# A change to a kernel

A Trainium2 kernel in raw Bass for eight cores. Each change is traced through the code before it is run; then its result is given, and at the end why.

## The inputs

From the reference program:

~~~python
D_MODEL = 2048
BATCH = 4
SEQ = 2048
DEPTH = 1
DEC_BATCH = 128
DEC_SEQ = 8
PAST_LEN = 16384
POOL_WINDOWS = (2, 4, 8, 16)
POOL_GROUPS = 4
POOL_GROUP_WIDTH = D_MODEL // 8
POOL_WIDTH = POOL_GROUPS * POOL_GROUP_WIDTH
POOL_BUF = 15
MLSTM_HEADS = 4
MLSTM_HEAD_DIM = D_MODEL // 4
MLSTM_WIDTH = MLSTM_HEADS * MLSTM_HEAD_DIM
MLSTM_CHUNK = 128
MEM_TOKENS = 256
MEM_HEADS = 4
MEM_HEAD_DIM = D_MODEL // 8
MEM_WIDTH = MEM_HEADS * MEM_HEAD_DIM
EPS = 1e-6
IN_SIZES = (POOL_WIDTH, POOL_WIDTH,
            MLSTM_WIDTH, MLSTM_WIDTH, MLSTM_WIDTH, MLSTM_WIDTH, MLSTM_WIDTH, MLSTM_HEADS, MLSTM_HEADS,
            MEM_WIDTH, MEM_WIDTH,
            D_MODEL, D_MODEL, D_MODEL)
N_IN = sum(IN_SIZES)
def setup_inputs(seed: int = 0) -> dict:
    key = jax.random.key(seed)
    ks = jax.random.split(key, 24)
    f32 = jnp.float32
    nrm = lambda k, s, sc=1.0: jax.random.normal(k, s, f32) * sc
    Dp, Db = DEPTH, DEC_BATCH
    return {
        "x_prompt": nrm(ks[0], (BATCH, SEQ, D_MODEL)),
        "x_sample": nrm(ks[1], (DEC_BATCH, DEC_SEQ, D_MODEL)),
        "state_pool": nrm(ks[2], (Dp, Db, POOL_BUF, POOL_WIDTH)),
        "state_mlstm_C": nrm(ks[3], (Dp, Db, MLSTM_HEADS, MLSTM_HEAD_DIM, MLSTM_HEAD_DIM)),
        "state_mlstm_n": nrm(ks[4], (Dp, Db, MLSTM_HEADS, MLSTM_HEAD_DIM)),
        "state_mlstm_m": nrm(ks[5], (Dp, Db, MLSTM_HEADS)),
        "cache_mem_k": nrm(ks[6], (Dp, Db, MEM_TOKENS, MEM_HEADS, MEM_HEAD_DIM)),
        "cache_mem_v": nrm(ks[7], (Dp, Db, MEM_TOKENS, MEM_HEADS, MEM_HEAD_DIM)),
        "mem_prompt": nrm(ks[8], (BATCH, MEM_TOKENS, D_MODEL)),
        "g_pre": 1.0 + nrm(ks[9], (Dp, D_MODEL), 0.1),
        "g_post": 1.0 + nrm(ks[10], (Dp, D_MODEL), 0.1),
        "w_in": nrm(ks[11], (Dp, D_MODEL, N_IN), D_MODEL ** -0.5),
        "b_mlstm_i": nrm(ks[12], (Dp, MLSTM_HEADS), 0.1),
        "b_mlstm_f": jnp.linspace(3.0, 6.0, MLSTM_HEADS, dtype=f32)[None, :] + nrm(ks[13], (Dp, MLSTM_HEADS), 0.1),
        "w_pool_grp": nrm(ks[14], (Dp, POOL_GROUPS, POOL_GROUP_WIDTH, POOL_GROUP_WIDTH), POOL_GROUP_WIDTH ** -0.5),
        "pool_scale": 1.0 + nrm(ks[15], (Dp, POOL_WIDTH), 0.1),
        "g_mem": 1.0 + nrm(ks[16], (Dp, D_MODEL), 0.1),
        "w_mem_kv": nrm(ks[17], (Dp, D_MODEL, 2 * MEM_WIDTH), D_MODEL ** -0.5),
        "w_br_pool": nrm(ks[18], (Dp, POOL_WIDTH, D_MODEL), POOL_WIDTH ** -0.5),
        "w_br_mlstm": nrm(ks[19], (Dp, MLSTM_WIDTH, D_MODEL), MLSTM_WIDTH ** -0.5),
        "w_br_mem": nrm(ks[20], (Dp, MEM_WIDTH, D_MODEL), MEM_WIDTH ** -0.5),
        "w_out": nrm(ks[21], (Dp, D_MODEL, D_MODEL), D_MODEL ** -0.5),
    }
~~~

## The kernel

This version passes the check below. Parts that the changes do not touch are left out, as marked.

~~~python
import numpy as np
from contextlib import ExitStack
import concourse.bass as bass
import concourse.mybir as mybir
from concourse.bass_utils import run_bass_kernel_spmd
F32 = mybir.dt.float32
BF16 = mybir.dt.bfloat16
AF = mybir.ActivationFunctionType
ALU = mybir.AluOpType
AX = mybir.AxisListType
D = 2048
KC = 16
NT = 9
NPF = 8
NG = 3
TG = 384
NIN = 20488
NCH = 17
OFF = dict(pv=0, pz=1024, q=2048, k=4096, v=6144, o=8192, z=10240, ig=12288, cq=12296, cz=13320,
           ga=14344, gb=16392, gc=18440)
EPS = 1e-6
SC = 512.0 ** -0.5
HEAD_BLOCKS = ("k", "v", "q", "o", "z")
W_IN_BLOCKS = [(n, c) for n, k in (("pv", 2), ("pz", 2), ("q", 4), ("k", 4), ("v", 4), ("o", 4), ("z", 4), ("cq", 2), ("cz", 2),
                                   ("ga", 4), ("gb", 4), ("gc", 4)) for c in range(k)]
BRANCHES = (("wbp", 0, 8, "ga"), ("wbm", 8, 16, "gb"), ("wbc", 24, 8, "gc"))
def front_steps():
    s = [("stats", 0), ("stats", 1)]
    fill = []
    for t in range(12):
        s += [("norm", t), ("stats", t + 2)]
        if t in (2, 5, 8):
            fill += [("cq", (t - 2) // 3, dc) for dc in range(8)]
        s += fill[0:3]
        fill = fill[3:]
    s += fill + [("kv", 0), ("kv", 1), ("norm", 12), ("stats", 14), ("kv", 2), ("gate", 0), ("kv", 3), ("norm", 13),
                 ("stats", 15), ("gate", 7), ("wscale",)]
    after = {(0, 1): [("gate", 1)], (0, 3): [("norm", 14), ("stats", 16)], (0, 5): [("gate", 2)], (0, 7): [("norm", 15), ("stats", 17)],
             (1, 0): [("gate", 3)], (1, 2): [("norm", 16), ("stats", 18)], (1, 4): [("gate", 4), ("norm", 17)], (1, 6): [("gate", 5)],
             (1, 7): [("norm", 18)], (1, 8): [("gate", 6), ("cqx",)]}
    for c in range(2):
        s.append(("prev", c))
        for i in range(NT):
            s.append(("proj", "pv", c, i))
            s += after.get((c, i), [])
    for c in range(2):
        for i in range(NT):
            n = c * 9 + i
            s.append(("proj", "pz", c, i))
            if c == 0:
                s.append(("gate", 8 + i))
            elif i % 2 == 0:
                s.append(("chain", i // 2))
            if n >= 2:
                s.append(("K", n - 2))
    return s
# ... lines 57 to 133 left out
def build():
    nc = bass.Bass("TRN2", target_bir_lowering=False)
    def di(n, s):
        return nc.dram_tensor(n, list(s), F32, kind="ExternalInput").ap()
    def do(n, s):
        return nc.dram_tensor(n, list(s), F32, kind="ExternalOutput").ap()
# ... lines 140 to 155 left out
    hps = nc.dram_tensor("hps", [NPF, 128, KC * 128], BF16).ap()
    yin = nc.dram_tensor("yin", [NT, 128, 32 * 128], BF16).ap()
    with ExitStack() as es:
        def sem(n):
            return es.enter_context(nc.semaphore(n))
        def sems(n, k):
            return [es.enter_context(nc.semaphore("%s%d" % (n, i))) for i in range(k)]
        def alloc(stack, n, s, d):
            return stack.enter_context(nc.sbuf_tensor("s_" + n, list(s), d))
        def sb(n, s, d):
            return alloc(es, n, s, d)
        hT = sb("hT", [128, KC, NT * 128], BF16)
        W = [sb("W%d" % i, [128, KC, 512], BF16) for i in range(2)]
        gbc = sb("gbc", [128, 2048], F32)
        Cst = gbc[:].rearrange("p (a b) -> p a b", a=4)
        nst = sb("nst", [128, 4], F32); nb = [sb("nb%d" % i, [128, 4], BF16) for i in range(2)]
        identf = sb("identf", [128, 128], F32); identb = sb("identb", [128, 128], BF16)
        uf = sb("uf", [128, 128], F32); ub = sb("ub", [128, 128], F32)
        of_ = sb("of", [128, 128], F32); ob = sb("ob", [128, 128], F32)
        rowm = sb("rowm", [128, 16], F32); rowmb = sb("rowmb", [128, 16], BF16); sel8 = sb("sel8", [128, 16], F32)
        selc = sb("selc", [128, 1], F32); onesb = sb("onesb", [128, 1], BF16)
        wg = sb("wg", [128, KC, 8], BF16); bifbc = sb("bifbc", [128, 8], F32)
        st = sb("st", [128, 3, 8], F32)
        G = sb("G", [128, NCH, 8], F32); lf = sb("lf", [128, NCH, 4], F32); t1 = sb("t1", [128, NCH, 4], F32)
        ball = sb("ball", [128, NCH, 4], F32); blast = sb("blast", [128, NCH, 4], F32); aall = sb("aall", [128, NCH, 4], F32)
# ... lines 181 to 185 left out
        small = sb("small", [128, 16], F32)
        msum = sb("msum", [128, NT, 4], F32); st_o = sb("st_o", [128, 3, 4], F32)
        low = ExitStack()
        band = alloc(low, "band", [128, 16, 128], BF16); bandb = alloc(low, "bandb", [120, 8, 128], BF16)
        wpg = alloc(low, "wpg", [128, 8, 256], BF16)
        R3 = alloc(low, "R3", [128, 4, NT + 1, 512], BF16)
        R3f = R3[:].rearrange("p a b c -> p (a b c)")
        memhT = R3f[:, 0:4096].rearrange("p (b c) -> p b c", c=256)
        Wx = R3f[:, 4096:12288].rearrange("p (k n) -> p k n", n=512)
        psbc = R3f[:, 12288:14336].bitcast(F32)
        gmb = R3f[:, 15360:19456].bitcast(F32)
        mid = ExitStack()
        KTp = alloc(mid, "KTp", [128, 8, 256], BF16); Vp = alloc(mid, "Vp", [128, 2, 1024], BF16)
        cqT = alloc(mid, "cqT", [128, 8, NT * 128], BF16)
        mx4 = alloc(mid, "mx4", [128, 4, 16], F32)
        one = ExitStack()
        xt = [alloc(one, "xt%d" % i, [128, D], F32) for i in range(2)]
        hn = [alloc(one, "hn%d" % i, [128, D], BF16) for i in range(2)]
        sqj = alloc(one, "sqj", [128, D], BF16)
        hp = [alloc(one, "hp%d" % i, [128, D], BF16) for i in range(2)]
        hp7 = alloc(one, "hp7", [128, D], BF16)
        kvf = [alloc(one, "kvf%d" % i, [128, 512], F32)[:] for i in range(2)]
        kvf += [R3[:, 3 - i, 8:10, :].rearrange("p a b -> p (a b)").bitcast(F32) for i in range(2)]
        one.close()
        two = ExitStack()
        KV = [alloc(two, "KV%d" % i, [128, 2048], BF16) for i in range(4)]
        bufb = alloc(two, "bufb", [120, 2, 1024], BF16)
        pT = [alloc(two, "pT%d" % i, [128, 1024], BF16) for i in range(2)]
        yat = [alloc(two, "yat%d" % i, [128, 1024], BF16) for i in range(2)]
        yfp = [alloc(two, "yfp%d" % i, [128, 1024], BF16) for i in range(2)]
        ea = [alloc(two, "ea%d" % i, [128, 1024], BF16) for i in range(2)]
        aTt = [alloc(two, "aTt%d" % i, [128, 1024], BF16) for i in range(2)]
        ot = alloc(two, "ot", [128, 1024], BF16)
        yfc = [alloc(two, "yfc%d" % i, [128, 1024], BF16) for i in range(2)]
        two.close()
        qx = gbc[:].bitcast(BF16).rearrange("p (c j t) -> p c j t", c=8, j=16)
        mid.close()
        hds = ExitStack()
        qT = R3f[:, 0:4 * NT * 128].rearrange("p (k t) -> p k t", k=4)
# ... lines 225 to 238 left out
        PT = band[:, 0:8, :]
# ... lines 240 to 248 left out
        MG = alloc(end, "MG", [128, 4, NT * 128], F32)
        bs = [alloc(end, "bs%d" % i, [128, TG], BF16) for i in range(4)]
        bt2 = [alloc(end, "bt2%d" % i, [128, TG], F32) for i in range(2)]
        xr = [yt2[i].bitcast(F32)[:, 0:D] for i in range(2)]
        og = [MG[:, i, 0:1024] for i in range(2)]
        osq = MG[:, 2, 0:256].bitcast(BF16)
        end.close()
        ps = [es.enter_context(nc.psum_tensor("ps%d" % i, [128, 512], F32)) for i in range(8)]
        psb = [p.bitcast(BF16) for p in ps]
        s_full = sems("full", 8); s_drn = sems("drn", 8)
        s_csp = sem("const_sp"); s_cpl = sem("const_pool"); s_gbc = sem("gbc"); s_gbm = sem("gbm")
        s_id = sem("ident"); s_W = sems("w", 5)
        s_xt = sems("xt", 2); s_sq = sem("sq"); s_std = sem("std"); s_rs = sem("rs"); s_hn = sem("hn")
        s_hps = sems("hps", 2); s_hp7 = sem("hp7"); s_qx = sem("qx"); s_kv = sems("kv", 4); s_kvu = sem("kv_used")
        s_kvo = sems("kvo", 4); s_pvo = sems("pvo", 4)
        s_ones = sem("ones"); s_wpg = sem("wpg"); s_buf = sem("bufb")
        s_yp = sems("yp", 2); s_yc = sems("yc", 2); s_ym = sems("ym", 2); s_ys = sem("ys")
        s_mx = sem("mx"); s_rc = sem("recip")
        s_g = sem("gates"); s_m0 = sem("m0"); s_m0s = sem("m0s"); s_mo = sem("m_out")
        s_hl = sems("hpl", 4); s_cb = sem("cb"); s_nb = sem("nb"); s_rr = sem("rr"); s_oz = sem("oz"); s_qs = sem("qs")
        s_c0l = sems("c0l", 2); s_c0s = sems("c0s", 2); s_c0b = sem("c0b"); s_kj = sem("kj")
        s_fnum = sem("fnum"); s_n0 = sem("n0"); s_rs2 = sem("rs2"); s_rrs = sem("rrs")
        s_nso = sem("ns_out"); s_npo = sem("np_out"); s_cpo = sem("cp_out")
        s_yt = sems("yt", 2); s_mg = sem("mg"); s_xr = sems("xr", 2); s_osq = sem("osq"); s_ors = sem("ors"); s_og = sem("og")
        s_ost = sem("ost"); s_yo = sems("y_out", 2); s_ps0 = sem("pool_out")
        fills = [0] * 8
        drains = [0] * 8
        use = {}
        def full(key):
            return s_full[use[key][0]], use[key][1]
        def drained(key):
            return s_drn[use[key][0]], use[key][2]
        def drained_once(key):
            return s_drn[use[key][0]], use[key][2] - 1
        def bank(key):
            return use[key][0]
# ... lines 285 to 305 left out
        def w_source(k):
            n, c = k
            if n in ("kv", "out"):
                return dict(kv=w_kv, out=w_out)[n][c], KC
            if n in ("wbp", "wbm", "wbc"):
                return dict(wbp=wbp, wbm=wbm, wbc=wbc)[n][c], 16 if n == "wbm" else 8
            return w_in[W_IN_BLOCKS.index((n, c))], KC
        def w_tile(k):
            return Wx if wslot[k] == 4 else W[wslot[k]][:]
        def norm_rows(t):
            if t < 9:
                return xm[t * 128:(t + 1) * 128, :]
            if t == 9:
                return xp[7 * 128:8 * 128, :]
            if t < 12:
                return memx[(t - 10) * 128:(t - 9) * 128, :]
            return xp[(t - 12) * 128:(t - 11) * 128, :]
        def norm_dst(t, half):
            if t < 9:
                return hT[:, half * 8:(half + 1) * 8, t * 128:(t + 1) * 128]
            if t in (10, 11):
                return memhT[:, half * 8:(half + 1) * 8, (t - 10) * 128:(t - 9) * 128]
            return (hp7 if t == 9 else hp[t % 2])[:, half * 1024:(half + 1) * 1024].rearrange("p (k t) -> p k t", k=8)
        def hp_free(t):
            return [(s_hps[t % 2], 16 * ((t - 12) // 2)), full(("gate", t - 14))] if t >= 14 else []
        def kv_used(n):
            return full(("ssc", 1)) if n == 15 else (s_kvu, n + 1 if n < 15 else n)
        def branch_groups():
            return [((db * 3 + bi) * NG + tg, db, bi, tg) for db in range(4) for bi in range(3) for tg in range(NG)]
        def out_steps():
            return [(i, cb) for cb in range(4) for i in range(2)] + [(i, cb) for i in range(2, NT) for cb in range(4)]
        def add_count(db, bi, tg, dc):
            return db * 24 + (bi - 1) * 12 + tg * 4 + dc + 1
        def yt_tiles(u, nk):
            return yt2[u % 2][:, 0:NG * nk * 128].rearrange("p (i k t) -> p i k t", i=NG, t=128)
        def soft(i):
            return mx4[:, 3 if i == 8 else i % 3, :]
        def ot_cols(i, c0, n):
            return R3[:, 2 + c0 // 512, 9, c0 % 512:c0 % 512 + n] if i % 2 else ot[:, c0:c0 + n]
        def head_cols(hh):
            return slice(hh * 256, (hh + 1) * 256)
        def si(h):
            return 8 + h % 2
        with nc.Block() as block:
            @block.tensor
            def _(pe):
                ring = {"p": 0, "q": 0, "p3": 0, "e": 0}
                def nxt(kind, n, base=0):
                    b = base + ring[kind]
                    ring[kind] = (ring[kind] + 1) % n
                    return b
                def take(key, b, outs=1, fill=1):
                    assert key not in use
                    if drains[b]:
                        pe.wait_ge(s_drn[b], drains[b])
                    fills[b] += fill
                    drains[b] += outs
                    use[key] = (b, fills[b], drains[b])
                    return b
                def group(out, lhs, rhs):
                    ins = None
                    for n in range(len(lhs)):
                        ins = pe.matmul(out, lhsT=lhs[n], rhs=rhs[n], start=(n == 0), stop=(n == len(lhs) - 1))
                    return ins
                def flip(b, srcs, bf=True):
                    ins = None
                    c = 0
                    for a in srcs:
                        ins = pe.transpose(out=(psb[b] if bf else ps[b])[0:a.shape[1], c:c + a.shape[0]], in_=a,
                                           identity=(identb if bf else identf)[0:a.shape[0], 0:a.shape[0]])
                        c += a.shape[0]
                    return ins
                def norm(t):
                    pe.wait_ge(s_hn, t + 1)
                    for half in range(2):
                        b = take(("norm", t, half), nxt("q", 2, 4))
                        flip(b, [hn[t % 2][:, (half * 8 + k) * 128:(half * 8 + k + 1) * 128] for k in range(8)]).then_inc(s_full[b], 1)
                def h_tile(i):
                    return [hT[:, k, i * 128:(i + 1) * 128] for k in range(KC)]
                def proj(key, i, wk, outs=1):
                    if i == 0:
                        pe.wait_ge(s_W[wslot[wk]], wcount[wk])
                    b = take(key, nxt("p", 4), outs)
                    group(ps[b][:], h_tile(i), [W[wslot[wk]][:, k, :] for k in range(KC)]).then_inc(s_full[b], 1)
                    wlast[wk] = key
                def cq(tg, dc):
                    wk = ("cq", dc // 4)
                    if tg == 0 and dc % 4 == 0:
                        pe.wait_ge(s_W[wslot[wk]], wcount[wk])
                    if dc == 0:
                        for half in range(2):
                            pe.wait_ge(*drained(("norm", tg * 3 + 2, half)))
                    b = take(("cq", tg, dc), nxt("p", 4))
                    c0 = (dc % 4) * 128
                    group(ps[b][:, 0:TG], [W[wslot[wk]][:, k, c0:c0 + 128] for k in range(KC)],
                          [hT[:, k, tg * TG:(tg + 1) * TG] for k in range(KC)]).then_inc(s_full[b], 1)
                    wlast[wk] = ("cq", tg, dc)
# ... lines 403 to 522 left out
                def mix_grp(i):
                    if i == 0:
                        pe.wait_ge(s_wpg, 1)
                    for hb in range(2):
                        pe.wait_ge(*drained(("band", i, hb)))
                        b = take(("grp", i, hb), nxt("p", 4))
                        for gg in range(2):
                            g = hb * 2 + gg
                            for ci in range(2):
                                ins = pe.matmul(ps[b][:, gg * 256:(gg + 1) * 256], lhsT=pT[i % 2][:, (g * 2 + ci) * 128:(g * 2 + ci + 1) * 128],
                                                rhs=wpg[:, g * 2 + ci, :], start=(ci == 0), stop=(ci == 1))
                        ins.then_inc(s_full[b], 1)
                def mix_sc(i):
                    if i == 0:
                        for dt_ in range(4, 8):
                            pe.wait_ge(*drained(("kt", dt_)))
                    for hb in range(2):
                        b = take(("sc", i, hb), nxt("p", 4))
                        for hh in range(2):
                            h = hb * 2 + hh
                            for dc in range(2):
                                ins = pe.matmul(ps[b][:, head_cols(hh)], lhsT=cqT[:, h * 2 + dc, i * 128:(i + 1) * 128],
                                                rhs=KTp[:, h * 2 + dc, :], start=(dc == 0), stop=(dc == 1))
                        ins.then_inc(s_full[b], 1)
                def scores(i, hb):
                    return ("sc", i, hb) if i < 8 else ("ssc", hb)
                def mix_av(i):
                    pe.wait_ge(*drained(("aT", i)))
                    if i == 0:
                        pe.wait_ge(*drained(("kv", 3, 1)))
                    for hb in range(2):
                        b = take(("av", i, hb), nxt("p", 4))
                        for hh in range(2):
                            h = hb * 2 + hh
                            for m in range(2):
                                ins = pe.matmul(ps[b][:, head_cols(hh)], lhsT=aTt[i % 2][:, (h * 2 + m) * 128:(h * 2 + m + 1) * 128],
                                                rhs=Vp[:, m, h * 256:(h + 1) * 256], start=(m == 0), stop=(m == 1))
                        ins.then_inc(s_full[b], 1)
# ... lines 561 to 590 left out
                def si_tiles(h):
                    return R3[:, 1, si(h), :], R3[:, 2, si(h), :]
                def prefix(n, h, ch):
                    u = h * 8 + ch
                    wk = ("k" if n == "fk" else "v", h)
                    sw = wslot[wk]
                    if ch == 0:
                        pe.wait_ge(s_W[sw], wcount[wk])
                    pe.wait_ge(s_hl[u % 4], 16 * (u // 4 + 1))
                    b = take((n, h, ch), nxt("p", 4))
                    group(ps[b][:], [hpl[u % 4][:, k * 128:(k + 1) * 128] for k in range(KC)], [W[sw][:, k, :] for k in range(KC)]).then_inc(s_full[b], 1)
                def acc(h):
                    for ch in range(8):
                        pe.wait_ge(*drained(("fk", h, ch)))
                        pe.wait_ge(*drained(("fv", h, ch)))
                    for kc in range(4):
                        b = take(("fa", h, kc), nxt("p", 4))
                        group(ps[b][:], [kpp[:, ch, kc * 128:(kc + 1) * 128] for ch in range(8)], [vpp[:, ch, :] for ch in range(8)]).then_inc(s_full[b], 1)
                    take(("fn", h), 6)
                    for kc in range(4):
                        ins = group(ps[6][:, 404 + kc:405 + kc], [kpp[:, ch, kc * 128:(kc + 1) * 128] for ch in range(8)], [onesb[:]] * 8)
                    ins.then_inc(s_full[6], 1)
                def queries(h, tg, dc):
                    wk = ("q", h)
                    if tg == 2 and dc == 0:
                        pe.wait_ge(s_W[wslot[wk]], wcount[wk])
                    b = take(("q", h, tg, dc), nxt("p", 4))
                    group(ps[b][:, 0:TG], [W[wslot[wk]][:, k, dc * 128:(dc + 1) * 128] for k in range(KC)],
                          [hT[:, k, tg * TG:(tg + 1) * TG] for k in range(KC)]).then_inc(s_full[b], 1)
                    wlast[wk] = ("q", h, tg, dc)
                def turn_k(h, i):
                    pe.wait_ge(*drained(("k", h, i)))
                    b = take(("kT", h, i), nxt("q", 2, 4))
                    flip(b, [R3[:, 1, i if i < 8 else si(h), c * 128:(c + 1) * 128] for c in range(4)]).then_inc(s_full[b], 1)
                def scores_of(h, i):
                    pe.wait_ge(*drained(("kT", h, i)))
                    for tg in ((i * 128) // TG,):
                        for dc in range(4):
                            pe.wait_ge(*drained(("q", h, tg, dc)))
                    b = take(("S", h, i), nxt("p", 4))
                    group(ps[b][:, 0:128], [kTt[(h * 9 + (i + 1) % 9) % 2][:, c * 128:(c + 1) * 128] for c in range(4)],
                          [qT[:, c, i * 128:(i + 1) * 128] for c in range(4)]).then_inc(s_full[b], 1)
                def pre(h):
                    scores_of(h, 8)
                    b = take(("qb", h), nxt("q", 2, 4))
                    flip(b, [qT[:, c, 1024:1152] for c in range(4)]).then_inc(s_full[b], 1)
                def update(h, i, half):
                    pe.wait_ge(*drained(("v", h, i)))
                    pe.wait_ge(*drained(("k", h, i)))
                    for kc in (2 * half, 2 * half + 1):
                        b = take(("U", h, i, kc), nxt("p", 4))
                        pe.matmul(ps[b][:], lhsT=R3[:, 1, i, kc * 128:(kc + 1) * 128], rhs=R3[:, 2, i, :], start=True, stop=True).then_inc(s_full[b], 1)
                    if half:
                        take(("nU", h, i), 6)
                        for kc in range(4):
                            ins = pe.matmul(ps[6][:, 400 + kc:401 + kc], lhsT=R3[:, 1, i, kc * 128:(kc + 1) * 128], rhs=onesb[:], start=True, stop=True)
                        ins.then_inc(s_full[6], 1)
                def numerator(h, i):
                    u = h * 8 + i
                    qi = [qT[:, c, i * 128:(i + 1) * 128] for c in range(4)]
                    pe.wait_ge(*drained(("S", h, i)))
                    pe.wait_ge(s_cb, u + 1)
                    pe.wait_ge(s_nb, u + 1)
                    take(("den", h, i), 6)
                    group(ps[6][:, 410:411], [PT[:, i, :]] + qi, [onesb[:]] + [nb[u % 2][:, c:c + 1] for c in range(4)]).then_inc(s_full[6], 1)
                    b = take(("num", h, i), nxt("p", 4))
                    group(ps[b][:], [PT[:, i, :]] + qi, [R3[:, 2, i, :]] + [Cb[u % 2][:, c, :] for c in range(4)]).then_inc(s_full[b], 1)
                def turn_y(h, i):
                    pe.wait_ge(*drained(("num", h, i)))
                    b = take(("ym", h, i), nxt("q", 2, 4))
                    flip(b, [by[i % 2][:, c * 128:(c + 1) * 128] for c in range(4)]).then_inc(s_full[b], 1)
                def unit(h, j):
# ... lines 663 to 672 left out
                    for c in range(4):
                        ins = pe.matmul(ps[7][32 * g:32 * g + 32, :], lhsT=qs[:, c, j, :], rhs=C0b[:, c * 512:(c + 1) * 512],
                                        start=False, stop=(j % 4 == 3 and c == 3), skip_group_check=True)
                    ins.then_inc(s_fnum, 1)
                    pe.wait_ge(s_kj, u + 1)
# ... lines 678 to 680 left out
                def post(h):
                    b = take(("ns", h), nxt("p", 4))
                    pe.matmul(ps[b][0:16, :], lhsT=rowmb[:], rhs=si_tiles(h)[0], start=True, stop=True).then_inc(s_full[b], 1)
                    take(("dens", h), 6)
                    pe.matmul(ps[6][:, 410:411], lhsT=PT_s[:], rhs=onesb[:], start=True, stop=True).then_inc(s_full[6], 1)
                    pe.wait_ge(*drained(("nums", h)))
                    b = take(("ys", h), nxt("q", 2, 4))
                    flip(b, [by_s[:, c * 128:(c + 1) * 128] for c in range(4)]).then_inc(s_full[b], 1)
# ... lines 689 to 732 left out
                    wlast[(gn, db)] = ("g", db, bi, tg, 3)
                    wlast[(wn, db)] = ("b", db, bi, tg, 3)
                for n, (i, cb) in enumerate(out_steps()):
                    if i == 0:
                        pe.wait_ge(s_W[cb], wcount[("out", cb)])
                    if n == 0:
                        pe.wait_ge(s_mg, 96)
                    b = take(("out", i, cb), (i % 2) * 4 + cb, 1)
                    group(ps[b][:], [mT[:, k, i * 128:(i + 1) * 128] for k in range(KC)], [W[cb][:, k, :] for k in range(KC)]).then_inc(s_full[b], 1)
            @block.scalar
            def _(act):
                def norm_stats(t):
                    act.wait_ge(s_xt[t % 2], 16 * (t // 2 + 1))
                    act.activation(out=sqj[:], in_=xt[t % 2][:], func=AF.Square, accum_out=st[:, t % 3, 0:1]).then_inc(s_sq, 1)
                    act.wait_ge(s_sq, t + 1)
                    act.activation(out=st[:, t % 3, 1:2], in_=st[:, t % 3, 0:1], func=AF.Sqrt, scale=1.0 / D, bias=EPS).then_inc(s_std, 1)
                def norm_out(t):
                    b = bank(("norm", t, 0))
                    act.wait_ge(*full(("norm", t, 0)))
                    for w in hp_free(t):
                        act.wait_ge(*w)
                    act.copy(out=norm_dst(t, 0), in_=psb[b][:, 0:1024].rearrange("p (k t) -> p k t", k=8)).then_inc(s_drn[b], 1)
                def copy_out(key, dst):
                    b = bank(key)
                    act.wait_ge(*full(key))
                    act.copy(out=dst, in_=psb[b][:, 0:dst.shape[-1]]).then_inc(s_drn[b], 1)
                def evac(key, dst, func=None, scale=None):
                    b = bank(key)
                    act.wait_ge(*full(key))
                    if func is not None:
                        act.activation(out=dst, in_=ps[b][:], func=func).then_inc(s_drn[b], 1)
                    elif scale is not None:
                        act.mul(out=dst, in_=ps[b][:], mul=scale).then_inc(s_drn[b], 1)
                    else:
                        act.copy(out=dst, in_=ps[b][:]).then_inc(s_drn[b], 1)
                def proj(n, c, i):
                    if n == "pv":
                        evac((n, c, i), R3[:, c, i, :])
                        return
                    if i == 0 and n == "pz":
                        act.wait_ge(s_wpg, 1)
                    if n == "pz" and i == 8:
                        act.wait_ge(s_pvo[3 - c], 16 if c else 16 * 16)
                    if n == "cz":
                        act.wait_ge(*full(("band", min(i + 1, 8), 1)))
                    evac((n, c, i), R3[:, c if n == "cz" else 2 + c, i, :], AF.Silu)
                nkv = 0
                for step in front_steps():
                    if step[0] == "stats":
                        norm_stats(step[1])
                    elif step[0] == "norm":
                        norm_out(step[1])
                    elif step[0] == "cq" and step[2] % 2 == 0:
                        _, tg, dc = step
                        b = bank(("cq", tg, dc))
# ... lines 788 to 799 left out
                    elif step == ("chain", 0):
                        fg = G[:, :, 4:8]
                        act.wait_ge(*drained(("gate", 16)))
                        act.activation(out=t1[:], in_=fg, func=AF.Abs).then_inc(s_g, 1)
                        act.wait_ge(s_g, 1)
                        act.activation(out=t1[:], in_=t1[:], func=AF.Exp, scale=-1.0).then_inc(s_g, 1)
                        act.wait_ge(s_g, 2)
                        act.activation(out=t1[:], in_=t1[:], func=AF.Ln, bias=1.0).then_inc(s_g, 1)
                    elif step == ("chain", 3):
                        act.wait_ge(s_g, 9)
                        act.activation(out=wall[:], in_=wall[:], func=AF.Exp).then_inc(s_g, 1)
                        act.wait_ge(s_g, 11)
                        act.activation(out=dall[:, 0:NCH, :], in_=dall[:, 0:NCH, :], func=AF.Exp).then_inc(s_g, 1)
                        act.wait_ge(s_g, 14)
                        act.activation(out=thr[:], in_=thr[:], func=AF.Exp, scale=-1.0).then_inc(s_g, 1)
                def weights(i, n):
                    act.wait_ge(s_mx, 3 * (n + 1))
                    if i < 8 and i >= 2:
                        act.wait_ge(*full(("aT", i - 2)))
                    elif i < 2:
# ... lines 820 to 858 left out
                for step in head_steps():
# ... lines 860 to 862 left out
                    elif op == "acc":
# ... lines 864 to 867 left out
                        for kc in range(4):
                            act.wait_ge(*drained(("fa", h, kc)))
                        act.activation(out=Cb[0][:], in_=Cst[:], func=AF.Copy, scale=dall[:, 8, h:h + 1]).then_inc(s_cb, 1)
                        act.wait_ge(*drained(("fn", h)))
                        act.activation(out=nb[0][:], in_=nst[:], func=AF.Copy, scale=dall[:, 8, h:h + 1]).then_inc(s_nb, 1)
                    elif op == "proj":
                        _, n, h, i = step
                        ri = i if i < 8 else si(h)
                        b = bank((n, h, i))
                        if n == "k":
                            act.wait_ge(*full((n, h, i)))
                            act.activation(out=R3[:, 1, ri, :], in_=ps[b][:], func=AF.Copy, scale=wall[:, 8 + i, h:h + 1]).then_inc(s_drn[b], 1)
                        elif n == "o":
                            evac((n, h, i), R3[:, 3, ri, :], AF.Sigmoid)
                        elif n == "z":
# ... lines 883 to 885 left out
                            evac((n, h, i), bz[u % 2][:], AF.Silu)
                    elif op == "q" and step[3] % 2 == 0:
                        _, h, tg, dc = step
                        b = bank(step)
# ... lines 890 to 898 left out
                    elif op == "load":
# ... lines 900 to 903 left out
                        act.copy(out=C0b[:], in_=C0f[u % 2][:]).then_inc(s_c0b, 1)
                    elif op == "U" and step[3] == 1 and step[2] < 7:
                        i = step[2]
                        u = h * 8 + i + 1
                        for kc in range(4):
                            act.wait_ge(*drained(("U", h, i, kc)))
                        if i:
                            act.wait_ge(*full(("num", h, i - 1)))
                        act.activation(out=Cb[u % 2][:], in_=Cst[:], func=AF.Copy, scale=dall[:, 9 + i, h:h + 1]).then_inc(s_cb, 1)
                        act.wait_ge(*drained(("nU", h, i)))
                        act.activation(out=nb[u % 2][:], in_=nst[:], func=AF.Copy, scale=dall[:, 9 + i, h:h + 1]).then_inc(s_nb, 1)
                    elif op == "ym":
                        u = h * 8 + step[2]
# ... lines 917 to 930 left out
                for _, db, bi, tg in branch_groups():
                    for dc in range(4):
                        if before[u % 4] is not None:
                            act.wait_ge(*drained(before[u % 4]))
                        before[u % 4] = ("b", db, bi, tg, dc)
                        b = bank(("g", db, bi, tg, dc))
                        act.wait_ge(*full(("g", db, bi, tg, dc)))
                        act.activation(out=bs[u % 4][:], in_=ps[b][:, 0:TG], func=AF.Sigmoid).then_inc(s_drn[b], 1)
                        u += 1
                act.wait_ge(s_mg, 96)
                for n, (i, cb) in enumerate(out_steps()):
                    b = bank(("out", i, cb))
                    act.wait_ge(*full(("out", i, cb)))
                    if n:
                        act.wait_ge(s_osq, n)
                    act.activation(out=osq, in_=ps[b][:], func=AF.Square, accum_out=msum[:, i, cb:cb + 1]).then_inc(s_osq, 1)
                    if cb == 3:
                        act.wait_ge(s_ors, 2 * i + 1)
                        act.activation(out=st_o[:, i % 3, 1:2], in_=st_o[:, i % 3, 0:1], func=AF.Sqrt, scale=1.0 / D, bias=EPS).then_inc(s_ost, 1)
            @block.vector
            def _(dve):
                def norm_scale(t):
                    dve.wait_ge(s_std, t + 1)
                    dve.reciprocal(out=st[:, t % 3, 2:3], in_=st[:, t % 3, 1:2]).then_inc(s_rs, 1)
                    dve.wait_ge(s_rs, t + 1)
                    if t >= 2:
                        dve.wait_ge(*full(("norm", t - 2, 1)))
                    dve.wait_ge(s_gbm if t in (10, 11) else s_gbc, 16)
                    dve.scalar_tensor_tensor(out=hn[t % 2][:], in0=xt[t % 2][:], scalar=st[:, t % 3, 2:3], in1=gmb if t in (10, 11) else gbc[:],
                                             op0=ALU.mult, op1=ALU.mult).then_inc(s_hn, 1)
                def norm_out(t):
                    b = bank(("norm", t, 1))
                    dve.wait_ge(*full(("norm", t, 1)))
                    for w in hp_free(t):
                        dve.wait_ge(*w)
                    dve.tensor_copy(out=norm_dst(t, 1), in_=psb[b][:, 0:1024].rearrange("p (k t) -> p k t", k=8)).then_inc(s_drn[b], 1)
                def evac(key, dst, src=None):
                    b = bank(key)
                    dve.wait_ge(*full(key))
                    dve.tensor_copy(out=dst, in_=ps[b][:] if src is None else src).then_inc(s_drn[b], 1)
                def spread(src, done=None):
                    for r in range(4):
                        dst = qx.rearrange("p c (g r) t -> p c g r t", r=4)[:, :, :, r, 8 * r:8 * r + 8]
                        dve.tensor_copy(out=dst, in_=src.rearrange("p c (g r t) -> p c g r t", r=4, t=8)[:, :, :, r, :]).then_inc(done or s_qx, 1)
# ... lines 975 to 1048 left out
                for step in front_steps():
# ... lines 1050 to 1083 left out
                    elif step[0] == "cqx":
                        dve.wait_ge(s_hn, 19)
                        dve.memset(gbc[:], 0.0).then_inc(s_qx, 1)
                        dve.wait_ge(s_qx, 1)
                        dve.wait_ge(*drained(("cq", 2, 6)))
# ... lines 1089 to 1092 left out
                def largest(i, n):
                    m4 = soft(i)
                    for hb in range(2):
                        key = ("sc", i, hb) if i < 8 else ("ssc", hb)
                        b = bank(key)
                        dve.wait_ge(*full(key))
                        dve.tensor_reduce(out=m4[:, hb * 2:hb * 2 + 2], in_=ps[b][:].rearrange("p (h m) -> p h m", h=2), axis=AX.X, op=ALU.max).then_inc(s_mx, 1)
                    dve.wait_ge(s_mx, n * 3 + 2)
                    dve.tensor_scalar(out=m4[:, 4:8], in0=m4[:, 0:4], scalar1=-1.0 / 16.0, scalar2=None, op0=ALU.mult).then_inc(s_mx, 1)
# ... lines 1102 to 1152 left out
                def acc(h):
                    if h:
                        dve.wait_ge(s_cpo, 16 * h)
                        dve.wait_ge(s_npo, 16 * h)
                    evac(("fa", h, 0), Cst[:, 0, :])
                    evac(("fa", h, 2), Cst[:, 2, :])
                    evac(("fn", h), nst[:], ps[6][:, 404:408])
                def pre(h):
# ... lines 1161 to 1170 left out
                    dve.scalar_tensor_tensor(out=nj, in0=psb[b][:, 0:512], scalar=dall[:, 16, h:h + 1], in1=n0e,
                                             op0=ALU.mult, op1=ALU.mult, accum_out=rr_s[:, 2:3]).then_inc(s_drn[b], 1)
                    for dc in range(4):
                        dve.wait_ge(*drained(("q", h, 2, dc)))
# ... lines 1175 to 1219 left out
                def unit(h, j):
                    u = h * 16 + j
                    for kc in range(4):
                        b = bank(("C0", h, j, kc))
                        dve.wait_ge(*full(("C0", h, j, kc)))
                        if kc == 0:
                            dve.wait_ge(s_c0b, u + 1)
                        dve.scalar_tensor_tensor(out=C0f[u % 2][:, kc * 512:(kc + 1) * 512], in0=C0f[u % 2][:, kc * 512:(kc + 1) * 512],
                                                 scalar=dsall[:, j, h:h + 1], in1=ps[b][:], op0=ALU.mult, op1=ALU.add).then_inc(s_drn[b], 1)
# ... lines 1229 to 1321 left out
                for i in range(NT):
# ... lines 1323 to 1328 left out
                    for hf in range(2):
# ... lines 1330 to 1332 left out
                        for q2 in range(2):
                            cb = hf * 2 + q2
                            b = bank(("out", i, cb))
                            dve.tensor_tensor(out=og[v % 2][:, q2 * 512:(q2 + 1) * 512], in0=ps[b][:], in1=gbc[:, cb * 512:(cb + 1) * 512],
                                              op=ALU.mult).then_inc(s_drn[b], 1)
                        dve.wait_ge(*drained(("out", i, hf * 2)))
# ... lines 1339 to 1344 left out
            @block.gpsimd
            def _(pool):
                def w_load(k):
                    if wbefore[k] is not None:
                        pool.wait_ge(*full(wlast[wbefore[k]]))
                    src, nk = w_source(k)
                    pool.dma_start(out=w_tile(k)[:, 0:nk, :], in_=src.rearrange("p (kc n) -> p kc n", n=512)).then_inc(s_W[wslot[k]], 16)
                def kv_load(n):
                    if n >= 4:
                        pool.wait_ge(*kv_used(n - 4))
                    pool.dma_start(out=KV[n % 4][:], in_=ckT[n] if n < 16 else cv[n - 16]).then_inc(s_kv[n % 4], 16)
                pool.dma_start(out=identb[:], in_=c_ident).then_inc(s_id, 16)
                pool.wait_ge(s_xt[1], 16)
                w_load(("cq", 0))
                pool.wait_ge(s_hn, 2)
                w_load(("cq", 1))
                pool.wait_ge(s_hn, 6)
                w_load(("kv", 0))
                pool.dma_start(out=band[:], in_=c_band).then_inc(s_cpl, 16)
                pool.dma_start(out=bandb[:], in_=c_bandb).then_inc(s_cpl, 16)
                pool.dma_start(out=rowmb[:], in_=c_rowm).then_inc(s_cpl, 16)
                pool.dma_start(out=wpg[:], in_=wpg_d.rearrange("g (ci p) d -> p (g ci) d", p=128)).then_inc(s_cpl, 16)
                pool.dma_start(out=wg[:], in_=w_g.rearrange("p (kc n) -> p kc n", n=8)).then_inc(s_cpl, 16)
                for k in wkeys[3:9]:
                    w_load(k)
                pool.wait_ge(s_hn, 19)
                for n in range(4):
                    kv_load(n)
                pool.wait_ge(*full(("norm", 18, 1)))
                for c2 in range(2):
                    pool.dma_start(out=bufb[:, c2, :], in_=spool[c2 * 8:(c2 + 1) * 8].rearrange("j r c -> (j r) c")).then_inc(s_buf, 16)
                w_load(("pz", 1))
                for n in range(4, 11):
                    kv_load(n)
                w_load(("cz", 0))
                for n in range(11, 16):
                    kv_load(n)
                w_load(("cz", 1))
                for n in range(16, 32):
                    kv_load(n)
                for k in wkeys[12:]:
                    w_load(k)
                for k in hkeys[0:2]:
                    w_load(k)
                pool.wait_ge(s_c0s[0], 16 * 32)
                pool.wait_ge(s_c0s[1], 16 * 32)
                pool.wait_ge(*drained(("nums", 3)))
                pool.wait_ge(*drained(("nU", 3, 7)))
                pool.wait_ge(*full(("ym", 3, 7)))
                for k in hkeys[2:]:
                    w_load(k)
                for k in okeys:
                    w_load(k)
            @block.sync
            def _(sp):
                def x_load(t):
                    if t >= 2:
                        sp.wait_ge(s_hn, t - 1)
                    sp.dma_start(out=xt[t % 2][:], in_=norm_rows(t)).then_inc(s_xt[t % 2], 16)
                def constants(part):
                    if part == 0:
                        sp.dma_start(out=gmb, in_=g_mem.partition_broadcast(128)).then_inc(s_gbm, 16)
                        sp.dma_start(out=psbc, in_=pscale.partition_broadcast(128)).then_inc(s_csp, 16)
                    else:
                        for dst, src in ((identf, c_ident), (uf, c_uf), (ub, c_ub), (of_, c_of), (ob, c_ob), (rowm, c_rowm), (sel8, c_sel8), (selc, c_selc)):
                            sp.dma_start(out=dst[:], in_=src).then_inc(s_csp, 16)
                        sp.dma_start(out=bifbc[:], in_=bif.partition_broadcast(128)).then_inc(s_csp, 16)
                x_load(0)
                sp.dma_start(out=gbc[:], in_=g_pre.partition_broadcast(128)).then_inc(s_gbc, 16)
                x_load(1)
                nkv = nkf = 0
                for step in front_steps():
                    if step[0] == "stats":
                        if step[1] + 2 < 19:
                            x_load(step[1] + 2)
                        if step[1] in (4, 8):
                            constants(step[1] // 8)
                    elif step[0] == "norm" and step[1] in (9, 12, 13, 14, 15, 16, 17, 18):
                        t = step[1]
                        sp.wait_ge(*drained(("norm", t, 0)))
                        sp.wait_ge(*drained(("norm", t, 1)))
                        if t == 9:
                            sp.dma_start(out=hps[7], in_=hp7[:]).then_inc(s_hp7, 16)
                        else:
                            sp.dma_start(out=hps[t - 12], in_=hp[t % 2][:]).then_inc(s_hps[t % 2], 16)
                    elif step[0] == "kv":
                        cb = step[1]
                        for i in range(2):
# ... lines 1433 to 1435 left out
                            nkv += 1
                    elif step[0] == "proj" and step[1] == "pv" and step[3] >= 7:
                        c = step[2]
                        sp.wait_ge(*drained(step[1:]))
# ... lines 1440 to 1460 left out
                def h_load(u):
                    if u >= 4:
                        sp.wait_ge(*full(("fv", (u - 4) // 8, (u - 4) % 8)))
                    sp.dma_start(out=hpl[u % 4][:], in_=hps[u % 8]).then_inc(s_hl[u % 4], 16)
# ... lines 1465 to 1469 left out
                def c0_load(u):
                    h, j = divmod(u, 16)
                    if u >= 2:
                        sp.wait_ge(s_c0s[u % 2], 16 * (u // 2))
                    sp.dma_start(out=C0f[u % 2][:], in_=sC[j, h]).then_inc(s_c0l[u % 2], 16)
                def n_load(h):
                    sp.dma_start(out=n0, in_=sn[:, h, :]).then_inc(s_n0, 16)
                    sp.dma_start(out=n0e, in_=bass.AP(sn.tensor, h * 512, [[2048, 16], [0, 8], [1, 512]])).then_inc(s_n0, 16)
                for u in range(4):
                    h_load(u)
                for step in head_steps():
                    op, h = step[0], step[1]
                    if op == "fv":
                        u = h * 8 + step[2] + 4
                        if u < 32:
                            h_load(u)
                    elif op == "acc" and h == 0:
                        n_load(0)
                        c0_load(0)
# ... lines 1489 to 1508 left out
                    elif op == "state":
                        for kc in range(4):
                            sp.wait_ge(*drained(("U", h, 7, kc)))
                        sp.dma_start(out=Cp[h], in_=gbc[:]).then_inc(s_cpo, 16)
                        sp.wait_ge(*drained(("nU", h, 7)))
                        sp.dma_start(out=np_[h], in_=nst[:]).then_inc(s_npo, 16)
# ... lines 1515 to 1523 left out
                for u, db, bi, tg in branch_groups():
# ... lines 1525 to 1528 left out
                    sp.dma_start(out=yt2[u % 2][:, 0:NG * nk * 128].rearrange("p (i n) -> p i n", i=NG),
                                 in_=yin[tg * NG:(tg + 1) * NG, :, kc0 * 128:(kc0 + nk) * 128].rearrange("i p n -> p i n")).then_inc(s_yt[u % 2], 16)
                sp.dma_start(out=gbc[:], in_=g_post.partition_broadcast(128)).then_inc(s_gbc, 16)
                def o_load(i):
                    if i >= 2:
                        sp.wait_ge(s_yo[i % 2], 16 * (i // 2))
                    else:
                        sp.wait_ge(*full(before[i]))
                    sp.dma_start(out=xr[i % 2], in_=xm[i * 128:(i + 1) * 128, :]).then_inc(s_xr[i % 2], 16)
# ... lines 1538 to 1550 left out
def _consts(s):
    t = np.arange(128)
    S, T = np.meshgrid(t, t, indexing="ij")
    uf = (S <= T).astype(np.float32)
    same = (S // 8 == T // 8)
# ... lines 1556 to 1561 left out
    for g, w in enumerate((2, 4, 8, 16)):
# ... lines 1563 to 1570 left out
        R, TT = np.meshgrid(r, t, indexing="ij")
# ... lines 1572 to 1584 left out
    def rows(w):
        k, n = w.shape
        return f(np.asarray(w).reshape(k // 128, 128, n).transpose(1, 0, 2).reshape(128, -1))
    def blocks(w):
        return np.stack([rows(w[:, c:c + 512]) for c in range(0, w.shape[1], 512)])
# ... lines 1590 to 1602 left out
        m.update(xm=f(xm), xp=f(xp), memx=f(mem_prompt[b]), spool=f(state_pool[0, sl]), sC=f(np.asarray(state_mlstm_C)[0, sl].reshape(16, 4, 512, 4, 128).transpose(0, 1, 4, 3, 2).reshape(16, 4, 128, 2048)),
                 sn=f(state_mlstm_n[0, sl]), sm=f(state_mlstm_m[0, sl]), ckT=f(np.asarray(cache_mem_k)[0, sl].reshape(16, 256, 8, 128).transpose(0, 3, 2, 1).reshape(16, 128, 2048)),
                 cv=f(np.asarray(cache_mem_v)[0, sl].reshape(16, 2, 128, 1024).transpose(0, 2, 1, 3).reshape(16, 128, 2048)))
# ... lines 1606 to 1608 left out
_NC = None
def kernel(x_prompt, x_sample, state_pool, state_mlstm_C, state_mlstm_n, state_mlstm_m, cache_mem_k, cache_mem_v, mem_prompt,
# ... lines 1611 to 1613 left out
    if _NC is None:
        _NC = build()
# ... lines 1616 to 1635 left out
~~~

## The check

Each version is built for the chip and then run in the instruction-level simulator with its race detector on. The run must end, and the outputs must be finite and agree with the reference within bounds. A version can fail by a data race, a semaphore race, a deadlock, NaN or inf, wrong values, a read of memory that it has not written, or a refusal by the build. The simulator fills memory that was never written with NaN and refuses most reads of bytes that still belong to an earlier tile.

## Change 1, to the kernel above

~~~diff
--- before.py
+++ after.py
@@ -195,14 +195,17 @@
         psbc = R3f[:, 12288:14336].bitcast(F32)
         gmb = R3f[:, 15360:19456].bitcast(F32)
         mid = ExitStack()
-        KTp = alloc(mid, "KTp", [128, 8, 256], BF16); Vp = alloc(mid, "Vp", [128, 2, 1024], BF16)
+        memkv = alloc(mid, "memkv", [128, 4096], BF16)
+        KTp = memkv[:, 0:2048].rearrange("p (k t) -> p k t", k=8); Vp = memkv[:, 2048:4096].rearrange("p (i n) -> p i n", i=2)
         cqT = alloc(mid, "cqT", [128, 8, NT * 128], BF16)
         mx4 = alloc(mid, "mx4", [128, 4, 16], F32)
         one = ExitStack()
-        xt = [alloc(one, "xt%d" % i, [128, D], F32) for i in range(2)]
+        xt = [alloc(one, "xt%d" % i, [128, D], F32)[:] for i in range(2)]
         hn = [alloc(one, "hn%d" % i, [128, D], BF16) for i in range(2)]
         sqj = alloc(one, "sqj", [128, D], BF16)
-        hp = [alloc(one, "hp%d" % i, [128, D], BF16) for i in range(2)]
+        hps2 = alloc(one, "hps2", [128, 2 * D], BF16)
+        hp = [hps2[:, i * D:(i + 1) * D] for i in range(2)]
+        xt += [memkv[:].bitcast(F32), hps2[:].bitcast(F32)]
         hp7 = alloc(one, "hp7", [128, D], BF16)
         kvf = [alloc(one, "kvf%d" % i, [128, 512], F32)[:] for i in range(2)]
         kvf += [R3[:, 3 - i, 8:10, :].rearrange("p a b -> p (a b)").bitcast(F32) for i in range(2)]
@@ -258,7 +261,7 @@
         s_full = sems("full", 8); s_drn = sems("drn", 8)
         s_csp = sem("const_sp"); s_cpl = sem("const_pool"); s_gbc = sem("gbc"); s_gbm = sem("gbm")
         s_id = sem("ident"); s_W = sems("w", 5)
-        s_xt = sems("xt", 2); s_sq = sem("sq"); s_std = sem("std"); s_rs = sem("rs"); s_hn = sem("hn")
+        s_xt = sems("xt", 4); s_sq = sem("sq"); s_std = sem("std"); s_rs = sem("rs"); s_hn = sem("hn")
         s_hps = sems("hps", 2); s_hp7 = sem("hp7"); s_qx = sem("qx"); s_kv = sems("kv", 4); s_kvu = sem("kv_used")
         s_kvo = sems("kvo", 4); s_pvo = sems("pvo", 4)
         s_ones = sem("ones"); s_wpg = sem("wpg"); s_buf = sem("bufb")
@@ -320,6 +323,10 @@
             if t < 12:
                 return memx[(t - 10) * 128:(t - 9) * 128, :]
             return xp[(t - 12) * 128:(t - 11) * 128, :]
+        def xbuf(t):
+            return t % 4 if t < 12 else t % 2
+        def x_count(t):
+            return 16 * (t // 4 + 1 if t < 12 else 4 + (t - 12) // 2)
         def norm_dst(t, half):
             if t < 9:
                 return hT[:, half * 8:(half + 1) * 8, t * 128:(t + 1) * 128]
@@ -742,8 +749,8 @@
             @block.scalar
             def _(act):
                 def norm_stats(t):
-                    act.wait_ge(s_xt[t % 2], 16 * (t // 2 + 1))
-                    act.activation(out=sqj[:], in_=xt[t % 2][:], func=AF.Square, accum_out=st[:, t % 3, 0:1]).then_inc(s_sq, 1)
+                    act.wait_ge(s_xt[xbuf(t)], x_count(t))
+                    act.activation(out=sqj[:], in_=xt[xbuf(t)], func=AF.Square, accum_out=st[:, t % 3, 0:1]).then_inc(s_sq, 1)
                     act.wait_ge(s_sq, t + 1)
                     act.activation(out=st[:, t % 3, 1:2], in_=st[:, t % 3, 0:1], func=AF.Sqrt, scale=1.0 / D, bias=EPS).then_inc(s_std, 1)
                 def norm_out(t):
@@ -956,7 +963,7 @@
                     if t >= 2:
                         dve.wait_ge(*full(("norm", t - 2, 1)))
                     dve.wait_ge(s_gbm if t in (10, 11) else s_gbc, 16)
-                    dve.scalar_tensor_tensor(out=hn[t % 2][:], in0=xt[t % 2][:], scalar=st[:, t % 3, 2:3], in1=gmb if t in (10, 11) else gbc[:],
+                    dve.scalar_tensor_tensor(out=hn[t % 2][:], in0=xt[xbuf(t)], scalar=st[:, t % 3, 2:3], in1=gmb if t in (10, 11) else gbc[:],
                                              op0=ALU.mult, op1=ALU.mult).then_inc(s_hn, 1)
                 def norm_out(t):
                     b = bank(("norm", t, 1))
@@ -1354,7 +1361,6 @@
                         pool.wait_ge(*kv_used(n - 4))
                     pool.dma_start(out=KV[n % 4][:], in_=ckT[n] if n < 16 else cv[n - 16]).then_inc(s_kv[n % 4], 16)
                 pool.dma_start(out=identb[:], in_=c_ident).then_inc(s_id, 16)
-                pool.wait_ge(s_xt[1], 16)
                 w_load(("cq", 0))
                 pool.wait_ge(s_hn, 2)
                 w_load(("cq", 1))
@@ -1398,9 +1404,9 @@
             @block.sync
             def _(sp):
                 def x_load(t):
-                    if t >= 2:
-                        sp.wait_ge(s_hn, t - 1)
-                    sp.dma_start(out=xt[t % 2][:], in_=norm_rows(t)).then_inc(s_xt[t % 2], 16)
+                    if t >= 4:
+                        sp.wait_ge(s_hn, t - 3 if t < 14 else t - 1)
+                    sp.dma_start(out=xt[xbuf(t)], in_=norm_rows(t)).then_inc(s_xt[xbuf(t)], 16)
                 def constants(part):
                     if part == 0:
                         sp.dma_start(out=gmb, in_=g_mem.partition_broadcast(128)).then_inc(s_gbm, 16)
@@ -1411,12 +1417,14 @@
                         sp.dma_start(out=bifbc[:], in_=bif.partition_broadcast(128)).then_inc(s_csp, 16)
                 x_load(0)
                 sp.dma_start(out=gbc[:], in_=g_pre.partition_broadcast(128)).then_inc(s_gbc, 16)
-                x_load(1)
+                for t in range(1, 4):
+                    x_load(t)
                 nkv = nkf = 0
                 for step in front_steps():
                     if step[0] == "stats":
-                        if step[1] + 2 < 19:
-                            x_load(step[1] + 2)
+                        t = step[1] + (4 if step[1] < 10 else 2)
+                        if (t < 14 or step[1] >= 12) and t < 19:
+                            x_load(t)
                         if step[1] in (4, 8):
                             constants(step[1] // 8)
                     elif step[0] == "norm" and step[1] in (9, 12, 13, 14, 15, 16, 17, 18):
~~~

### Trace

1. The diff in order.
 - Allocations: `memkv` [128, 4096] BF16 replaces `KTp` and `Vp`, which become views of it. `hps2` replaces the two `hp` tiles. `xt` gains slots 2 (`memkv` as F32) and 3 (`hps2` as F32).
 - `s_xt` grows from 2 to 4 semaphores.
 - `xbuf(t)` and `x_count(t)` give the slot and the semaphore target.
 - ScalarE `norm_stats` and VectorE `norm_scale` index through `xbuf`.
 - The GpSimd queue loses `pool.wait_ge(s_xt[1], 16)`.
 - Sync: `x_load` has new waits, four loads open the kernel, and the load schedule inside `front_steps()` changes.

2. Space and shapes. `KTp` had 8·256·2 = 4096 bytes and `Vp` 2·1024·2 = 4096; `memkv` has 8192. Two `hp` tiles had 2·4096 bytes; `hps2` has 8192. Growth is zero. Viewed as F32, each is [128, 2048], the shape of an `xt` tile. `hp[i]` is a 2048-column slice, so `hp[t % 2][:]` and the slice in `norm_dst` keep their shapes. All operands stay in SBUF on engines that may use it. No refusal shows here.

3. Does slot 2 collide with `KTp` and `Vp`? Tiles 2, 6 and 10 use slot 2. The `("kv", 0)` step comes after the loop that ends with `("norm", 11)`, and its operand `memhT` is filled by `norm_dst` for t = 10 and 11. Tile 10's rows reach `memhT` only through `hn`, so its VectorE read of slot 2 comes earlier in that data chain. The PE lines of the kv step are left out. On the printed chain, tile 10 is finished before projected memory keys can exist.

4. Does slot 3 collide with `hp`? Tiles 3, 7 and 11 use slot 3. The first write of `hp` is `norm_out(12)`, behind `full(("norm", 12, 0))`. PE's `norm(12)` waits `s_hn` at 13, which is after tile 11's `scalar_tensor_tensor` read slot 3. ScalarE's Square of tile 11 precedes that through `s_std`. The wait `pe.wait_ge(s_hn, t + 1)` closes this alias.

5. Slot reuse in `x_load`. For t = 4 the wait is `s_hn` ≥ 1, so tile 0 has been scaled. For t = 11 it is 8, covering tile 7. For t = 12, slot 0 last held tile 8 and the wait is 9. For t = 13, slot 1 held tile 9 and the wait is 10. For t = 14, slot 0 held tile 12 and the wait is 13. For t = 18 the wait is 17, covering tile 16. Each is right if every tile is loaded once.

6. Removed GpSimd wait. It held `w_load(("cq", 0))` until tile 1 had landed. The destination is a `W` tile or `Wx`, not an `xt` slot, and `proj`/`cq` still wait on `s_W`. Tile 1's ScalarE reader has its own `s_xt` wait, and the VectorE reader follows it through `s_std`. Nothing printed uses the removed wait for ordering of bytes.

7. Is every tile loaded exactly once? The line is `t = step[1] + (4 if step[1] < 10 else 2)`, guarded by `(t < 14 or step[1] >= 12) and t < 19`.
 - Stats 0: t = 4. Stats 5: t = 9. Stats 8: t = 12. Stats 9: t = 13.
 - Stats 10: the offset is now 2, so t = 12. The guard's `t < 14` is true, so `x_load(12)` is issued again.
 - Stats 11: t = 13, guard true, `x_load(13)` is issued again.
 - Stats 12: t = 14. Stats 16: t = 18. Stats 17 and 18 give 19 and 20 and are skipped.
 So tiles 12 and 13 are loaded twice, and no line skips the second load.

8. What orders the two loads of tile 12? On the sync queue the order is: `x_load(12)` at stats 8 (wait `s_hn` ≥ 9), `constants(1)`, `x_load(13)` at stats 9 (wait `s_hn` ≥ 10), then `x_load(12)` at stats 10 (wait `s_hn` ≥ 9, already met). The sync handler for `("norm", 9)` comes after stats 10. No wait on `s_xt[0]` lies between the two loads. The `s_hn` value of 10 says tiles 0 to 9 are scaled; it says nothing about the first load of tile 12. Both DMAs write all of `xt[0]`. The Trainium skill's DMA page states that two DMAs through the same engine or queue are not ordered in their writes, and that only the completion semaphore orders them. The two writes carry equal bytes, but they are unordered accesses to one buffer.

9. Do the readers also collide? ScalarE's `norm_stats(12)` waits `x_count(12)` = 16·4 = 64. Tiles 0, 4, 8 and the first load of 12 supply 64; the duplicate brings the total to 80. After 64 the Square may read `xt[0]` while the duplicate is still writing it. No wait requires 80 before that read. Furthermore, with both in flight, increments from the duplicate can help reach 64, the shared-semaphore hazard the DMA page describes. That is a semaphore fault beside the data fault.

10. Does the surplus do harm later? `x_count(14)` = 16·(4 + 1) = 80, which the duplicate alone satisfies. The true load of tile 14 waits `s_hn` ≥ 13 and then raises the count to 96. ScalarE's `norm_stats(14)` follows its `norm_out(12)`, which needs PE's transpose after `s_hn` 13, but nothing makes it await the new load's data. It may read tile 12's bytes, or read during the write. Tiles 16 and 18 expect 96 and 112 while the real totals are 112 and 128, so they too pass one load early. Slot 1 repeats this: the duplicate of 13 brings 80, and tile 15 waits for 80. The rows concerned feed `hps`, so wrong state values would follow.

11. Could the extra increments hang anything? Every wait is `wait_ge`, and counts are only too high. The sync waits rest on `s_hn`, which VectorE increments once per tile. No hang follows from this.

12. Uninitialised bytes: slots 2 and 3 are written by `x_load(2)` and `x_load(3)` before their `s_xt` waits of 16. No NaN read follows.

13. Weighing. The aliases on `memkv` and `hps2` hold. The fault is the repeated loading of tiles 12 and 13. The earliest consequence is the pair of unordered writes to `xt[0]`, present in the issue order itself; reads racing with the duplicate follow, then early waits for tiles 14 to 18. The semaphore race on `s_xt[0]` and wrong values are the next candidates, both later than the overlapping writes. The forecast is a data race.

Verdict before the run: it fails with a data race (chance of passing: 3 in 100).

### Result

The version failed with a data race.

~~~text
RaceCondition: Single-core race (core 0)
WRITE(s_xt0) without proper synchronization with prior op WRITE(s_xt0) that updates xt0 to 64, but this WRITE only waited on xt0 >= 48. Both are SDMA packets (numbered per (queue, engine) ring, over the whole run, in the order their producers registered them): prior is packets on HWDGE queue of SP (qSPDynamicHW) engines 0,1,2,3,4,5,6,7,8,9,10,11,12,13,14,15 (#15 on engine 0); current is packets on HWDGE queue of SP (qSPDynamicHW) engines 0,1,2,3,4,5,6,7,8,9,10,11,12,13,14,15 (#26 on engine 0): same ring (engine 0), but no packet from #15 up to (not including) #26 carries DMB or WB, and a bit o [cut]
Prior Instruction I-22046 :  SP DMACopy out=[dt.float32@s_xt0_set:[[2048, 128], [1, 2048]]] in=[dt.float32@xp_set:[[2048, 128], [1, 2048]]] queue=qSPDynamicHW mode=Copy oob_is_err=True cce_op=AluOpType.bypass single_packet=False ant_dge_precooked=True  update:S[xt0]+=16
Current Instruction I-22059 :  SP DMACopy out=[dt.float32@s_xt0_set:[[2048, 128], [1, 2048]]] in=[dt.float32@xp_set:[[2048, 128], [1, 2048]]] queue=qSPDynamicHW mode=Copy oob_is_err=True cce_op=AluOpType.bypass single_packet=False ant_dge_precooked=True  update:S[xt0]+=16
~~~

## Trying a fix

Steps 7 and 8 found it: WRITE #15 on `s_xt0` is tile 12's load at stats 8, reaching 64; WRITE #26 is its repeat at stats 10, waiting only for tile 8's 48. The guard must skip stats 10 and 11, which also removes tile 13's repeat.

~~~diff
--- before.py
+++ after.py
@@ -1424,5 +1424,5 @@
                     if step[0] == "stats":
                         t = step[1] + (4 if step[1] < 10 else 2)
-                        if (t < 14 or step[1] >= 12) and t < 19:
+                        if (step[1] < 10 or step[1] >= 12) and t < 19:
                             x_load(t)
                         if step[1] in (4, 8):
~~~

Stats 0 to 9 now load tiles 4 to 13, stats 12 to 16 load 14 to 18, and the totals match `x_count`: 64 for tiles 12 and 13, then 80, 96 and 112. Each load's `s_hn` wait covers its slot's previous tile. No wait, buffer or semaphore is added. The remaining risk is a left-out line that touches `memkv` or `hps2` earlier than the printed chain suggests; that seems small. Chance of passing: 94 in 100.

The patched version passed the check.

The run confirms that one load per tile removes the repeated writes and leaves no other fault for this check to report; it was not run on a chip. The new guard cures the fault, adds no wait and gives up nothing: the four slots, the early loads and the dropped GpSimd wait stay. That `memkv` and `hps2` are safe is shown for the checked program as a whole.

## Why change 1 failed

The deciding rule is on the Trainium skill's DMA page: being on one queue or engine does not order the writes of two DMAs; a wait on the first one's completion semaphore does. The repeat's `s_hn` wait was already met by work on older tiles, so it said nothing of the first copy. Before the change, `x_load(step[1] + 2)` named each tile once.

A chip would be exposed too. The duplicate writes equal bytes, but it takes the count to 80, which `norm_stats(14)` accepts before tile 14 need have landed. Wrong values there are possible, not run: they depend on whether tile 14 lands before that read.

The trace in hindsight. The forecast of a data race was right. Step 7 decided it by running the loop to stats 10 and 11, and step 8 found the pair that the message names. Recounted, the totals on slot 0 hold: 64 after the first load of 12, 80 after its repeat and 96 after tile 14. The slot 1 figures hold as well.

Step 3 rested partly on left-out PE lines, as it said. The patched version settles for the checker the doubts over the `memkv` and `hps2` aliases and the removed GpSimd wait, since it keeps all three.

The further faults of steps 9 and 10, the read during the duplicate write and the early waits, have no source in the patched version: there slot 0 reaches 64 only with the one load of tile 12, and 80 only with the one load of tile 14. Their effect on values was not run.

To carry over. When a change deepens a prefetch and shortens it again partway, list every index the schedule issues across the switch and check that each appears exactly once. A repeated load can overlap its first copy, and it shifts every later semaphore count on that slot.
